# A change to a kernel

A Trainium2 kernel in raw Bass. Each change is traced through the code before it is run; then its result is given, and at the end why.

## The inputs

From the reference program:

~~~python
D_MODEL = 1024
BATCH = 1
SEQ = 256
DEPTH = 1
MIX_WIDTH = D_MODEL
HEAD_DIM = 64
ATTN_WIDTH = MIX_WIDTH // 2
N_ATTN_HEADS = ATTN_WIDTH // HEAD_DIM
CONV_WIDTH = MIX_WIDTH - ATTN_WIDTH
CONV_GROUPS = 8
CONV_KERNEL = 31
MOBA_BLOCK = 256
MOBA_TOPK = 3
Q_CHUNK = 32
N_BUCKETS = 32
MAX_DISTANCE = 1024
FFN_HIDDEN = 2816
FFN_CONV = 3
EPS = 1e-6
NEG = -1e30
kernel_name = "hymba_moba_conformer_convffn_adaln"
_drawn_inputs = setup_inputs
def setup_inputs(seed: int = 0) -> dict:
    key = jax.random.key(seed)
    ks = jax.random.split(key, 20)
    D, F = D_MODEL, FFN_HIDDEN
    n_in = 3 * ATTN_WIDTH + 2 * CONV_WIDTH
    nrm = jax.random.normal
    f32 = jnp.float32
    return {
        "x": nrm(ks[0], (BATCH, SEQ, D), f32),
        "c": nrm(ks[1], (BATCH, D), f32),
        "rel_bias": 0.5 * nrm(ks[2], (N_ATTN_HEADS, N_BUCKETS), f32),
        "ada_w": 0.5 * D ** -0.5 * nrm(ks[3], (DEPTH, D, 6 * D), f32),
        "ada_b": 0.02 * nrm(ks[4], (DEPTH, 6 * D), f32),
        "norm1_g": 1.0 + 0.05 * nrm(ks[5], (DEPTH, D), f32),
        "w_in": D ** -0.5 * nrm(ks[6], (DEPTH, D, n_in), f32),
        "q_norm_g": 1.0 + 0.05 * nrm(ks[7], (DEPTH, HEAD_DIM), f32),
        "k_norm_g": 1.0 + 0.05 * nrm(ks[8], (DEPTH, HEAD_DIM), f32),
        "conv_dw_w": CONV_KERNEL ** -0.5 * nrm(ks[9], (DEPTH, CONV_KERNEL, CONV_WIDTH), f32),
        "conv_dw_b": 0.02 * nrm(ks[10], (DEPTH, CONV_WIDTH), f32),
        "conv_norm_g": 1.0 + 0.05 * nrm(ks[11], (DEPTH, CONV_WIDTH), f32),
        "conv_norm_b": 0.02 * nrm(ks[12], (DEPTH, CONV_WIDTH), f32),
        "w_out": MIX_WIDTH ** -0.5 * nrm(ks[13], (DEPTH, MIX_WIDTH, D), f32),
        "norm2_g": 1.0 + 0.05 * nrm(ks[14], (DEPTH, D), f32),
        "w_up": D ** -0.5 * nrm(ks[15], (DEPTH, D, 2 * F), f32),
        "ffn_dw_w": FFN_CONV ** -0.5 * nrm(ks[16], (DEPTH, FFN_CONV, 2 * F), f32),
        "ffn_dw_b": 0.02 * nrm(ks[17], (DEPTH, 2 * F), f32),
        "w_down": F ** -0.5 * nrm(ks[18], (DEPTH, F, D), f32),
    }
def setup_inputs(seed=0):
    import zlib
    import numpy as np
    out = dict(_drawn_inputs(seed))
    spreads = {}
    factors = {'rel_bias': 2.933,
     'ada_b': 2.775,
     'norm1_g': 6.585,
     'q_norm_g': 8.0,
     'k_norm_g': 8.0,
     'conv_dw_b': 8.0,
     'conv_norm_g': 7.189,
     'conv_norm_b': 29.733,
     'norm2_g': 3.757,
     'ffn_dw_b': 8.0}
    for name, (base, spread) in spreads.items():
        noise = np.random.default_rng([zlib.crc32(name.encode()), seed]).standard_normal(out[name].shape)
        drawn = base * np.exp(spread * noise) if base else spread * noise
        out[name] = __import__('jax').numpy.asarray(drawn.astype(out[name].dtype))
    for name, factor in factors.items():
        out[name] = (out[name] * factor).astype(out[name].dtype)
    return out
~~~

## The kernel

This version passes the check below. Parts that the changes do not touch are left out, as marked.

~~~python
import math
from contextlib import ExitStack
import numpy as np
import concourse.bass as bass
from concourse import mybir
D_MODEL, SEQ = 1024, 256
HEADS, HEAD_DIM = 8, 64
CONV_TAPS, FFN_TAPS = 31, 3
FFN_HIDDEN = 2816
N_BUCKETS, MAX_DISTANCE = 32, 1024
EPS, NEG = 1e-6, -1e30
P = 128
KT = D_MODEL // P
ST = SEQ // P
CT = D_MODEL // 2 // P
FT = FFN_HIDDEN // P
SLOT = 2048
ADA_GROUPS = [(0, 1, 2, 3), (4, 5, 10, 11), (6, 7, 8, 9)]
UP_DOWN = [("up", 0), ("up", 1)]
for _i in range(FT // 2):
# ... lines 21 to 28 stand in the diff
          ("ada", 3), ("ada", 4), ("ada", 5), ("ada", 6), ("ada", 7), ("conv", 2)]
_ada = KT
for _s in [("conv", j) for j in range(FIRST, CT)] + [("qk", j) for j in range(CT)] + [("v", 0), ("v", 1)]:
    if _s not in STREAM:
        STREAM.append(_s)
    for _ in range(ADA_AFTER.get(_s, 0)):
        STREAM.append(("ada", _ada))
# ... lines 36 to 42 stand in the diff
RAW, PARTS = 6, 3
PIECE = SLOT // 4
COLS = {}
_at = 0
for _name, _n in [("c", KT), ("norm1_g", KT), ("norm2_g", KT), ("sh1_b", KT), ("sc1_b", KT), ("sh2_b", KT),
                  ("sc2_b", KT), ("conv_w", CT * CONV_TAPS), ("conv_b", CT), ("gn_g", CT), ("gn_b", CT),
                  ("ffn_w", 2 * FT * FFN_TAPS), ("ffn_b", 2 * FT), ("q_g", 1), ("k_g", 1)]:
    COLS[_name] = (_at, _n)
    _at += _n
# ... lines 52 to 58 stand in the diff
    nf = np.maximum(d, 1).astype(np.float32)
    large = exact + (np.log(nf / np.float32(exact)) / np.float32(math.log(MAX_DISTANCE / exact))
# ... lines 61 to 63 left out
def hymba_layer(nc, stream, x_t, x_rows, cols_in, ada_b_gates, rel_bias, out):
# ... lines 65 to 68 left out
    with ctx:
        def sb(name, shape, dt=f32):
            return ctx.enter_context(nc.sbuf_tensor(name, shape, dt))
        def sem(name):
            return ctx.enter_context(nc.semaphore(name))
        bank = [ctx.enter_context(nc.psum_tensor(f"bank{i}", [P, 512], f32)) for i in range(8)]
# ... lines 75 to 78 left out
        xmod = sb("xmod", [P, KT, SEQ])
        act_hi = sb("act_hi", [P, KT, SEQ], f32r)
        act_lo = sb("act_lo", [P, KT, SEQ], f32r)
        xr = sb("xr", [P, ST, D_MODEL])
        gate = sb("gate", [P, 2, D_MODEL])
        cols = sb("cols", [P, N_COLS])
        silu_c = sb("silu_c", [P, KT])
        gates_b = sb("gates_b", [P, 512])
        mod_rows = sb("mod_rows", [P, 512])
        scale = sb("scale", [P, 2, KT])
# ... lines 89 to 91 left out
        ident = sb("ident", [P, P])
        ones = sb("ones", [P, P])
        half_mean = sb("half_mean", [P, P])
        to_group = sb("to_group", [P, 8, 16])
        from_group = sb("from_group", [16, 8, P])
        pick = sb("pick", [P, 1])
        table = sb("table", [HEADS, N_BUCKETS])
        bias_rows = sb("bias_rows", [HEADS, 384])
        bias = sb("bias", [P, HEADS, SEQ])
        glu_gate = sb("glu_gate", [P, 2, SEQ])
        glu = sb("glu", [P, CT, SEQ + CONV_TAPS - 1])
        conv = sb("conv", [P, CT, SEQ])
        gn_stat = sb("gn_stat", [P, ST * 8])
# ... lines 105 to 111 stand in the diff
        q_gain = sb("q_gain", [P, 1])
        v = gate[:, 1, :].rearrange("p (t n) -> p t n", t=ST)
        prob = sb("prob", [P, 3, 384])
        prob_t = sb("prob_t", [P, 2, 384])
        peak = sb("peak", [P, 2 * HEADS])
        npeak = sb("npeak", [P, 2 * HEADS])
        total = sb("total", [P, 2 * HEADS])
        rtotal = sb("rtotal", [P, 2 * HEADS])
# ... lines 120 to 133 left out
        raw_ready = [sem(f"raw_ready{i}") for i in range(RAW)]
        cols_ready, xt_left, xt_right, xr_ready = (sem(s) for s in ("cols_ready", "xt_left", "xt_right", "xr_ready"))
        gates_b_ready, table_ready = sem("gates_b_ready"), sem("table_ready")
        rows_filled, rows_stored, bias_ready = sem("rows_filled"), sem("rows_stored"), sem("bias_ready")
        norm1_copied, norm1_turned, norm1_read, norm1_scale = (
            sem(s) for s in ("norm1_copied", "norm1_turned", "norm1_read", "norm1_scale"))
        pool_step, ones_ready, consts_ready = sem("pool_step"), sem("ones_ready"), sem("consts_ready")
        ada_used, w_used = sem("ada_used"), sem("w_used")
        hi_piece, lo_piece = sem("hi_piece"), sem("lo_piece")
# ... lines 143 to 149 stand in the diff
        sig_ready, glu_ready = sem("sig_ready"), sem("glu_ready")
        tap = sem("tap")
        qk_raw, qk_sq_ready, qk_ssq, qk_std, qk_inverted, qk_turned, qk_rs, qk_bc, qk_normed = (
            sem(s) for s in ("qk_raw", "qk_sq_ready", "qk_ssq", "qk_std", "qk_inverted", "qk_turned", "qk_rs", "qk_bc", "qk_normed"))
        v_ready, rinv_ready, xhat_ready, mixed = sem("v_ready"), sem("rinv_ready"), sem("xhat_ready"), sem("mixed")
        scores, biased, peaked, exped, inverted, normed, turned, turned_copied, attended, att_hi, att_lo = (
            sem(s) for s in ("scores", "biased", "peaked", "exped", "inverted", "normed", "turned", "turned_copied",
                             "attended", "att_hi", "att_lo"))
        gn_mean, gn_centred, gn_sq, gn_ssq, gn_std, gn_inverted, gn_turned, gn_rs, gn_bc, gn_scaled, gn_silu, mix_hi, mix_lo = (
            sem(s) for s in ("gn_mean", "gn_centred", "gn_sq", "gn_ssq", "gn_std", "gn_inverted", "gn_turned", "gn_rs", "gn_bc", "gn_scaled",
# ... lines 160 to 165 left out
        out_part, out_ready, out_left, stored = sem("out_part"), sem("out_ready"), sem("out_left"), sem("stored")
        def col(name, i=0):
            a, _ = COLS[name]
# ... lines 169 to 172 left out
        def slot(kind, i):
            return raw[:, AT[kind, i] % RAW, :]
        def arrived(eng, kind, i):
            n = AT[kind, i]
            eng.wait_ge(raw_ready[n % RAW], 16 * (n // RAW + 1))
# ... lines 178 to 190 stand in the diff
            sp.dma_start(xt[:, 0:KT // 2, :], x_t[:, 0:KT // 2, :]).then_inc(xt_left, 16)
            sp.dma_start(xt[:, KT // 2:, :], x_t[:, KT // 2:, :]).then_inc(xt_right, 16)
            sp.dma_start(cols[:, :], cols_in).then_inc(cols_ready, 16)
            for n, (kind, i) in enumerate(STREAM):
                if n >= RAW:
                    k0, i0 = STREAM[n - RAW]
                    if k0 == "ada":
                        sp.wait_ge(ada_used, i0 + 1)
                    else:
                        sp.wait_ge(lo_done, SP_AT[k0, i0] + 1)
                sp.dma_start(raw[:, n % RAW, :], stream[n]).then_inc(raw_ready[n % RAW], 16)
                if (kind, i) == ("v", 1):
# ... lines 203 to 209 stand in the diff
            for i in range(2 * ST - 1):
                sp.wait_ge(out_ready, i + 1)
# ... lines 212 to 216 left out
        def _(pool):
# ... lines 218 to 247 left out
            def fill_rows(some):
                for b, lo, hi in some:
                    n = hi - lo + 1
                    nc.gpsimd.tensor_copy(bias_rows[:, P - 1 + lo:P + hi],
                                          table[:, b:b + 1].to_broadcast([HEADS, n])).then_inc(rows_filled, 1)
            for k in range(POOL_LOWS):
# ... lines 254 to 257 left out
                nc.gpsimd.tensor_tensor(act_lo[:, k, :], xmod[:, k, :], act_hi[:, k, :].bitcast(f32),
                                        ALU.subtract).then_inc(xn_lo_pool, 1)
            fill_rows(buckets[27:])
# ... lines 261 to 267 stand in the diff
            for t in range(ST):
                pool.wait_ge(x2_part, 2 * t + 1)
                nc.gpsimd.tensor_tensor(xr[:, t, 0:512], xr[:, t, 0:512], tmp[:, 2 * t, :], ALU.add).then_inc(x2_left, 1)
            for k in range(1, KT, 2):
                pool.wait_ge(xn2_hi, k + 1)
                nc.gpsimd.tensor_tensor(act_lo[:, k, :], xt[:, k, :], act_hi[:, k, :].bitcast(f32),
                                        ALU.subtract).then_inc(xn2_lo_pool, 1)
            pool.wait_ge(out_part, 2 * ST)
# ... lines 276 to 278 left out
        def _(act):
            def split_hi(m):
                if m >= len(SPLIT):
                    return
                arrived(act, *SPLIT[m])
                if m >= PARTS:
                    act.wait_ge(w_used, m - PARTS + 1)
                nc.scalar.activation(w_hi[:, m % PARTS, :], slot(*SPLIT[m]), ACT.Copy).then_inc(hi_done, 1)
# ... lines 287 to 326 left out
            def qk_raw_out(j):
                act.wait_ge(w_used, SP_AT["qk", j] + 1)
                nc.scalar.activation(qk[:, j, :], bank[j % 2][:, :], ACT.Copy).then_inc(qk_raw, 1)
                if j >= 2:
                    act.wait_ge(qk_ssq, j - 1)
                nc.scalar.activation(qk_sq[:, j % 2, :], bank[j % 2][:, :], ACT.Square).then_inc(qk_sq_ready, 1)
            def after(m):
                kind, i = SPLIT[m]
                if kind == "conv":
                    conv_gate(i)
# ... lines 337 to 342 stand in the diff
            for m in range(SP_AT["v", 1] + 1):
                if m >= 1:
                    after(m - 1)
                if 1 <= m <= SP_AT["v", 1] - 2:
                    split_hi(m + 2)
            def exps(h):
                for t, (a, b, _) in enumerate(ROWS):
# ... lines 350 to 353 left out
            def turn_copy(h):
# ... lines 355 to 357 left out
                nc.scalar.activation(prob_t[:, h % 2, :], bank[2][:, 0:384], ACT.Copy).then_inc(turned_copied, 1)
            def att_hi_part(j):
                act.wait_ge(attended, 2 * j + 2)
# ... lines 361 to 368 stand in the diff
                    nc.scalar.activation(xmod[:, CT + j, :], conv[:, j, :], ACT.Silu, bias=col("gn_b", j)).then_inc(gn_silu, 1)
            nc.scalar.activation(half2[:, 0:1], eps[:, :], ACT.Exp)
            act.wait_ge(w_used, SP_AT["v", 1] + 1)
            for t in range(ST):
                nc.scalar.activation(v[:, t, :], bank[4 + t][:, :], ACT.Copy).then_inc(v_ready, 1)
            exps(0)
            for h in range(HEADS):
                if h % 2 == 0 and h >= 2:
                    att_hi_part(h // 2 - 1)
                if h + 1 < HEADS:
# ... lines 379 to 390 stand in the diff
                t = i // 2
                if i == 2 * ST - 1:
                    act.wait_ge(x2_half, t + 1)
                    act.wait_ge(x2_sq_last, 1)
                    nc.scalar.activation(rms2[:, t:t + 1], ssq2[:, i:i + 1], ACT.Sqrt, scale=1.0 / D_MODEL,
# ... lines 396 to 413 left out
            for k in range(KT):
                act.wait_ge(x2_turned, k - k % 2 + 2)
                nc.scalar.activation(xt[:, k, :], bank[k // 2][:, (k % 2) * SEQ:(k % 2) * SEQ + SEQ], ACT.Identity,
                                     scale=scale[:, 1, k:k + 1], bias=shift[:, 1, k:k + 1]).then_inc(xn2_full, 1)
            split_hi(SP_AT["up", 2])
            def tap_two(t):
# ... lines 420 to 422 left out
                for g in range(2):
                    nc.scalar.activation(ug[:, t % 2, g, :], bank[4 + 2 * (t % 2) + g][:, 0:SEQ], ACT.Identity,
                                         scale=col("ffn_w", (g * FT + t) * FFN_TAPS + 2),
# ... lines 426 to 447 left out
        def _(dve):
            def split_lo(m):
                if m >= len(SPLIT):
                    return
                dve.wait_ge(hi_done, m + 1)
                arrived(dve, *SPLIT[m])
                if m >= PARTS:
                    dve.wait_ge(w_used, m - PARTS + 1)
                nc.vector.tensor_tensor(w_lo[:, m % PARTS, :], slot(*SPLIT[m]),
                                        w_hi[:, m % PARTS, :].bitcast(f32), ALU.subtract).then_inc(lo_done, 1)
# ... lines 458 to 473 left out
            def xn_low(k):
                dve.wait_ge(xn_full, k + 1)
                dve.wait_ge(xn_hi, k + 1)
                nc.vector.tensor_tensor(act_lo[:, k, :], xmod[:, k, :], act_hi[:, k, :].bitcast(f32),
                                        ALU.subtract).then_inc(xn_lo, 1)
            def norm1_columns(k):
                dve.wait_ge(norm1_turned, k + 1)
                columns = bank[6 + k % 2]
                nc.vector.tensor_tensor(shift[:, 0, k:k + 1], columns[:, 2 * k:2 * k + 1], col("sh1_b", k), ALU.add)
                nc.vector.tensor_tensor(scale[:, 0, k:k + 1], columns[:, 2 * k + 1:2 * k + 2], col("sc1_b", k),
                                        ALU.add).then_inc(norm1_read, 1)
                dve.wait_ge(norm1_read, k + 1)
# ... lines 486 to 497 stand in the diff
                                        cols_of("sc2_b").rearrange("p (q j) -> p q j", q=2), ALU.add).then_inc(mod_cols_read, 1)
                dve.wait_ge(mod_cols_read, 1)
                nc.vector.scalar_tensor_tensor(scale[:, 1, :], scale[:, 1, :], 1.0, cols_of("norm2_g"), ALU.add,
                                               ALU.mult).then_inc(mod_cols_read, 1)
                dve.wait_ge(mod_cols_read, 2)
            for k in range(KT):
                nc.vector.tensor_tensor(xt[:, k, :], xt[:, k, :], rinv[:, :], ALU.mult).then_inc(xhat_ready, 1)
# ... lines 505 to 517 left out
            def taps(n):
                for n_tap in range(done_taps[0], min(done_taps[0] + n, len(TAPS))):
                    j, i = TAPS[n_tap]
                    if glus[0] <= j:
                        return
                    w = col("conv_w", j * CONV_TAPS + i)
                    if i == 0:
                        dve.wait_ge(glu_ready, j + 1)
                        nc.vector.tensor_scalar(conv_sum(j), glu[:, j, 0:SEQ], w, col("conv_b", j), ALU.mult,
# ... lines 527 to 534 stand in the diff
                kind, j = SPLIT[m]
                if kind == "conv":
                    dve.wait_ge(sig_ready, j + 1)
                    nc.vector.tensor_tensor(glu[:, j, CONV_TAPS - 1:], bank[4 + j if j < FIRST else j % 2][:, SEQ:2 * SEQ],
                                            glu_gate[:, j % 2, :], ALU.mult).then_inc(glu_ready, 1)
                    glus[0] += 1
            dve.wait_ge(consts_ready, 1)
            for m in range(SP_AT["v", 0] + 1):
                if m >= 1:
# ... lines 544 to 556 stand in the diff
                    dve.wait_ge(gn_bc, j // 2 + 1)
                    half = slice((j % 2) * SEQ, (j % 2) * SEQ + SEQ)
                    nc.vector.scalar_tensor_tensor(conv[:, j, :], conv[:, j, :], col("gn_g", j),
                                                   bank[GN_BANK[j // 2]][:, half], ALU.mult, ALU.mult).then_inc(gn_scaled, 1)
            def mix_parts():
                for j in range(CT):
                    dve.wait_ge(gn_silu, j + 1)
                    nc.vector.tensor_copy(act_hi[:, CT + j, :], xmod[:, CT + j, :]).then_inc(mix_hi, 1)
                for j in range(CT):
                    dve.wait_ge(mix_hi, j + 1)
                    nc.vector.tensor_tensor(act_lo[:, CT + j, :], xmod[:, CT + j, :], act_hi[:, CT + j, :].bitcast(f32),
                                            ALU.subtract).then_inc(mix_lo, 1)
            def qk_normalise(j):
                dve.wait_ge(qk_bc, j + 1)
# ... lines 571 to 591 stand in the diff
                    dve.wait_ge(turned, h - 2)
                for t, (a, b, c) in enumerate(ROWS):
                    n = 2 * h + t
                    nc.vector.tensor_tensor_reduce(prob[:, h % 3, a:b], bank[h % 2][:, a:b], bias[:, h, SEQ - 1 - c::-1],
                                                   1.0, 2 * NEG, ALU.add, ALU.max, peak[:, n:n + 1]).then_inc(biased, 1)
                dve.wait_ge(biased, 2 * h + 2)
                nc.vector.tensor_scalar(npeak[:, 2 * h:2 * h + 2], peak[:, 2 * h:2 * h + 2], -1.0, None,
                                        ALU.mult).then_inc(peaked, 1)
            def normalise(h):
# ... lines 601 to 603 left out
                for t, (a, b, _) in enumerate(ROWS):
                    n = 2 * h + t
                    last = nc.vector.tensor_scalar(prob[:, h % 3, a:b], prob[:, h % 3, a:b], rtotal[:, n:n + 1], None,
                                                   ALU.mult)
                last.then_inc(normed, 1)
            def att_lo_part(j):
                dve.wait_ge(att_hi, j + 1)
                nc.vector.tensor_tensor(act_lo[:, j, :], bank[3][:, 0:SEQ], act_hi[:, j, :].bitcast(f32),
                                        ALU.subtract).then_inc(att_lo, 1)
            dve.wait_ge(bias_ready, 16)
            add_bias(0)
# ... lines 615 to 645 stand in the diff
                nc.vector.reciprocal(rinv2[:, t:t + 1], rms2[:, t:t + 1]).then_inc(x2_rs, 1)
                dve.wait_ge(x2_rs, t + 1)
                nc.vector.tensor_scalar(diag[:, t, :], ident[:, :], rinv2[:, t:t + 1], None, ALU.mult).then_inc(x2_diag, 1)
            def gated_mixer(i):
                half = slice((i % 2) * 512, (i % 2) * 512 + 512)
                dve.wait_ge(mixed, i + 1)
                nc.vector.tensor_tensor(tmp[:, i, :], bank[OUT_BANK + i][:, :], gate[:, 0, half], ALU.mult).then_inc(x2_part, 1)
            for t in range(ST):
# ... lines 654 to 658 left out
                nc.vector.tensor_tensor(xr[:, t, 512:], xr[:, t, 512:], tmp[:, 2 * t + 1, :], ALU.add).then_inc(x2_right, 1)
            dve.wait_ge(x2_right, ST)
# ... lines 661 to 667 stand in the diff
                if k % 2 == 1:
                    dve.wait_ge(xn2_hi, k)
                    nc.vector.tensor_tensor(act_lo[:, k - 1, :], xt[:, k - 1, :], act_hi[:, k - 1, :].bitcast(f32),
                                            ALU.subtract).then_inc(xn2_lo, 1)
# ... lines 672 to 721 left out
        def _(pe):
# ... lines 723 to 734 left out
                pe.wait_ge(hi_done, m + 1)
# ... lines 736 to 750 stand in the diff
                last.then_inc(mod_cols_ready, 1)
            def keep_clock(n, to):
                for _ in range(n):
                    nc.tensor.transpose(bank[to][:, 0:P], ident[:, :], ident[:, :])
            pe.wait_ge(ones_ready, 1)
            for _ in range(8):
                nc.tensor.matmul(bank[3][:, 0:P], ones[:, :], ones[:, :], start=True, stop=True)
# ... lines 758 to 825 left out
            def pair(m, to):
                for c in range(2):
                    for k in range(KT):
                        last = product(bank[to][:, c * SEQ:(c + 1) * SEQ], weights(m, k * 2 * P + c * P, P),
# ... lines 830 to 839 stand in the diff
                pe.wait_ge(glu_ready, j - 1)
                pair(m, j % 2)
                later_ada(("conv", j))
            def qk_squares(j):
                pe.wait_ge(qk_sq_ready, j + 1)
                for t in range(ST):
                    for part in range(2):
# ... lines 847 to 857 left out
            for j in range(CT):
                m = SP_AT["qk", j]
                ready(m)
                if j < 2:
                    pe.wait_ge(glu_ready, CT - 1 + j)
                else:
                    pe.wait_ge(qk_sq_ready, j - 1)
                pair(m, j % 2)
                if j >= 1:
                    qk_squares(j - 1)
# ... lines 868 to 903 stand in the diff
                    if c % 2 == 1:
                        last.then_inc(gn_bc, 1)
            def v_half(i, t):
                m = SP_AT["v", i]
                ready(m)
                for k in range(KT // 2):
                    kk = i * KT // 2 + k
# ... lines 911 to 939 stand in the diff
                    last = nc.tensor.matmul(bank[h % 2][:, a:b], qk[r, j, t * P:(t + 1) * P], qk[r, j, SEQ:SEQ + b - a],
                                            start=True, stop=True)
                last.then_inc(scores, 1)
            def head_turn(h):
# ... lines 944 to 949 stand in the diff
                last.then_inc(turned, 1)
            def head_values(h):
                pe.wait_ge(turned_copied, h + 1)
                r = slice(64 * (h % 2), 64 * (h % 2) + 64)
                if h % 2 == 0 and h >= 2:
                    pe.wait_ge(att_lo, h // 2)
                nc.tensor.matmul(bank[3][r, 0:SEQ], v[:, 0, h * 64:(h + 1) * 64], prob_t[:, h % 2, 0:SEQ],
# ... lines 957 to 966 stand in the diff
                if k >= CT:
                    pe.wait_ge(mix_lo, k - CT + 1)
                else:
                    pe.wait_ge(att_lo, k + 1)
                for b in banks:
                    t, n = b // 2, b % 2
                    last = product(bank[OUT_BANK + b][:, :], acts(k, t * P, P),
                                   weights(m, (i % 2) * D_MODEL + n * 512, 512), i == 0, i == KT - 1)
# ... lines 975 to 1020 stand in the diff
                    out_part(7, [b]).then_inc(mixed, 1)
# ... lines 1022 to 1028 stand in the diff
                pe.wait_ge(x2_diag, t + 1)
                pe.wait_ge(x2_left, t + 1)
                pe.wait_ge(x2_right, t + 1)
                for k in range(KT):
                    last = nc.tensor.matmul(bank[k // 2][:, (k % 2) * SEQ + t * P:(k % 2) * SEQ + (t + 1) * P],
                                            xr[:, t, k * P:(k + 1) * P], diag[:, t, :], start=True, stop=True)
# ... lines 1035 to 1057 left out
            def up(t):
# ... lines 1059 to 1086 left out
def _layout(x, c, rel_bias, ada_w, ada_b, norm1_g, w_in, q_norm_g, k_norm_g, conv_dw_w, conv_dw_b, conv_norm_g,
# ... lines 1088 to 1095 left out
    ada = a["ada_w"][0].reshape(KT, P, 12, 512)
# ... lines 1097 to 1153 left out
~~~

## The check

Each version is built for the chip and then run in the instruction-level simulator with its race detector on. The run must end, and the outputs must be finite and agree with the reference within bounds. A version can fail by a data race, a semaphore race, a deadlock, NaN or inf, wrong values, a read of memory that it has not written, or a refusal by the build. The simulator fills memory that was never written with NaN and refuses most reads of bytes that still belong to an earlier tile. The race detector takes semaphore waits and drains, with what follows from them, as order. Queue order serves between TensorE's matmuls and transposes, except in the row-tile case below; on another engine it does not order a compute instruction's write after an earlier compute instruction's read, whatever the distance. It also counts as data races, when nothing orders them, two engines on one PSUM bank and 32-partition quadrant, reads included; two matmuls from different row tiles of one tiling mode into one bank and quadrant; and two Pool instructions in which different Q7 cores both read or both write the same 16 partitions, the cores being counted from each operand's start partition. A wait on an engine's compute instruction covers its earlier compute instructions. Most reads of SBUF or PSUM bytes last written under another tensor's name are refused, padding included.

## Change 1, to the kernel above

~~~diff
--- before.py
+++ after.py
@@ -21,8 +21,11 @@
     if _i + 1 < FT // 2:
         UP_DOWN += [("up", 2 * _i + 2), ("up", 2 * _i + 3)]
     UP_DOWN += [("down", _i)]
-ADA_AFTER = {("conv", 2): 1, ("conv", 3): 1, ("qk", 0): 1, ("qk", 1): 1, ("qk", 2): 1, ("qk", 3): 2}
-ADA_AT_HEAD = (2, 2, 1)
+ADA_AFTER = {("conv", 2): 2, ("conv", 3): 2, ("qk", 0): 2, ("qk", 1): 2, ("qk", 2): 2, ("qk", 3): 2}
+ADA_IN_V = (1, 1)
+ADA_AT_HEAD = (1, 1)
+TAPS_A_TILE = 13
+TAPS_AT_HEAD = (2, 8, 6)
 SHARED_K = 3
 FIRST = 2
 STREAM = [("ada", 0), ("conv", 0), ("ada", 1), ("ada", 2), ("conv", 1),
@@ -36,7 +39,7 @@
         _ada += 1
 ADA_LATE = range(_ada, 3 * KT)
 STREAM += [("ada", n) for n in ADA_LATE] + [("out", j) for j in range(4)] + UP_DOWN
-OUT_TILES = [0, 1, 4, 5, 6, 7, 2, 3]
+OUT_TILES = list(range(KT))
 SPLIT = [x for x in STREAM if x[0] != "ada"]
 AT = {x: n for n, x in enumerate(STREAM)}
 SP_AT = {x: m for m, x in enumerate(SPLIT)}
@@ -52,7 +55,6 @@
 N_COLS = _at
 TAPS = [(t, i) for p in (0, 2) for i in range(CONV_TAPS) for t in (p, p + 1)]
 PAIR_TAPS = (len(TAPS) // 2, len(TAPS))
-CONV_BANK = (7, 3)
 def bucket_ranges():
     d = np.arange(SEQ)
     exact = N_BUCKETS // 2
@@ -105,7 +107,7 @@
         gn_inv = sb("gn_inv", [P, ST * 8])
         gn_rstd = sb("gn_rstd", [8, SEQ])
         qk = sb("qk", [P, CT, 2 * SEQ])
-        qk_sq = gate[:, 0, :].rearrange("p (a b) -> p a b", a=2)
+        qk_sq = xr[:, 0, :].rearrange("p (a b) -> p a b", a=2)
         qk_stat = sb("qk_stat", [P, ST * 16])
         qk_inv = sb("qk_inv", [P, ST * 16])
         qk_rstd = sb("qk_rstd", [16, SEQ])
@@ -143,7 +145,7 @@
         hi_done, lo_done = sem("hi_done"), sem("lo_done")
         silu_c_ready, xsq_left, xsq_right, ssq_ready, rms_ready = (
             sem(s) for s in ("silu_c_ready", "xsq_left", "xsq_right", "ssq_ready", "rms_ready"))
-        mod_done, mod_rows_ready, mod_cols_ready = sem("mod_done"), sem("mod_rows_ready"), sem("mod_cols_ready")
+        mod_rows_ready, mod_cols_ready = sem("mod_rows_ready"), sem("mod_cols_ready")
         mod_cols_read = sem("mod_cols_read")
         gate_bc, gate_ready, gate2_ready = sem("gate_bc"), sem("gate_ready"), sem("gate2_ready")
         xn_full, xn_hi, xn_lo, xn_lo_pool = (sem(s) for s in ("xn_full", "xn_hi", "xn_lo", "xn_lo_pool"))
@@ -178,13 +180,15 @@
         def parts(m):
             return w_hi[:, m % PARTS, :], w_lo[:, m % PARTS, :]
         def conv_sum(j):
-            return bank[CONV_BANK[j // 2]][:, (j % 2) * SEQ:(j % 2) * SEQ + SEQ]
+            return conv[:, j, :]
         POOL_LOWS = 5
         ROWS = [(0, P, P), (P, 384, 0)]
-        GN_BANK = (6, 5)
+        QK_BANK = (0, 1, 3, 2)
         OUT_BANK = 4
-        HIGH_AT_HEAD = {0: SP_AT["out", 0], 2: SP_AT["out", 1], 4: SP_AT["out", 2], 5: SP_AT["out", 3], 6: SP_AT["up", 0]}
-        LOW_AT_HEAD = {1: SP_AT["out", 0], 4: SP_AT["out", 1], 5: SP_AT["out", 2], 6: SP_AT["out", 3], 7: SP_AT["up", 0]}
+        GN_BANK = (1, 0)
+        gn_area = bank[3][:, SEQ:2 * SEQ]
+        HIGH_AT_HEAD = {0: SP_AT["out", 0], 2: SP_AT["out", 1], 4: SP_AT["out", 2], 5: SP_AT["out", 3]}
+        LOW_AT_HEAD = {0: SP_AT["out", 0], 3: SP_AT["out", 1], 5: SP_AT["out", 2], 6: SP_AT["out", 3]}
         block = ctx.enter_context(nc.Block())
         @block.sync
         def _(sp):
@@ -203,7 +207,7 @@
                     sp.wait_ge(rows_stored, 16)
                     sp.dma_start(bias[:, :, :], bass.AP(toeplitz_rows.tensor, 0, [[1, P], [384, HEADS], [1, SEQ]])
                                  ).then_inc(bias_ready, 16)
-                if (kind, i) == ("qk", 3):
+                if (kind, i) == ("conv", 3):
                     sp.dma_start(gates_b[:, :], ada_b_gates).then_inc(gates_b_ready, 16)
                 if (kind, i) == ("up", 0):
                     sp.dma_start(xr[:, :, :], x_rows).then_inc(xr_ready, 16)
@@ -261,7 +265,7 @@
             pool.wait_ge(rows_filled, 2 + len(buckets))
             pool.dma_start(toeplitz_rows, bias_rows[:, :]).then_inc(rows_stored, 16)
             for g in range(2):
-                pool.wait_ge(gn_centred, g + 1)
+                pool.wait_ge(gn_centred, 1 if g == 0 else 3)
                 nc.gpsimd.tensor_tensor(xmod[:, 2 * g:2 * g + 2, :], conv[:, 2 * g:2 * g + 2, :],
                                         conv[:, 2 * g:2 * g + 2, :], ALU.mult).then_inc(gn_sq, 1)
             pool.wait_ge(xr_ready, 16)
@@ -337,6 +341,9 @@
                 elif kind == "qk":
                     qk_raw_out(i)
                     if i == CT - 1:
+                        for n, b in enumerate((3, 5)):
+                            act.wait_ge(gate_bc, n + 1)
+                            nc.scalar.activation(gate[:, 0, n * 512:n * 512 + 512], bank[b][:, :], ACT.Copy).then_inc(gate_ready, 1)
                         act.wait_ge(qk_ssq, CT)
                         nc.scalar.activation(qk_stat[:, :], bank[6][:, 0:ST * 16], ACT.Sqrt, scale=1.0 / HEAD_DIM,
                                              bias=eps[:, :]).then_inc(qk_std, 1)
@@ -361,8 +368,14 @@
                 nc.scalar.activation(act_hi[:, j, :], bank[3][:, 0:SEQ], ACT.Copy).then_inc(att_hi, 1)
             def gn_deviation():
                 act.wait_ge(gn_ssq, 1)
-                nc.scalar.activation(gn_stat[:, :], bank[6][:, 0:ST * 8], ACT.Sqrt, scale=1.0 / 64,
+                nc.scalar.activation(gn_stat[:, :], bank[0][:, 0:ST * 8], ACT.Sqrt, scale=1.0 / 64,
                                      bias=eps[:, :]).then_inc(gn_std, 1)
+            def mod_rows_out():
+                act.wait_ge(ada_used, 3 * KT)
+                nc.scalar.activation(mod_rows[:, :], bank[7][:, :], ACT.Copy).then_inc(mod_rows_ready, 1)
+            def gn_rstd_out():
+                act.wait_ge(gn_turned, 1)
+                nc.scalar.activation(gn_rstd[:, :], bank[0][0:8, SEQ:2 * SEQ], ACT.Copy).then_inc(gn_rs, 1)
             def gn_swish():
                 for j in range(CT):
                     act.wait_ge(gn_scaled, j + 1)
@@ -379,12 +392,16 @@
                     exps(h + 1)
                 turn_copy(h)
                 if h == 1:
+                    mod_rows_out()
+                elif h == 6:
                     gn_deviation()
-                if h == 4:
-                    gn_swish()
+                elif h == 7:
+                    gn_rstd_out()
                 if h in HIGH_AT_HEAD:
                     split_hi(HIGH_AT_HEAD[h])
             att_hi_part(CT - 1)
+            gn_swish()
+            split_hi(SP_AT["up", 0])
             nc.scalar.activation(half2[:, 0:1], eps[:, :], ACT.Sqrt)
             split_hi(SP_AT["up", 1])
             for i in range(2 * ST):
@@ -486,12 +503,9 @@
                 nc.vector.scalar_tensor_tensor(scale[:, 0, k:k + 1], scale[:, 0, k:k + 1], 1.0, col("norm1_g", k), ALU.add,
                                                ALU.mult).then_inc(norm1_scale, 1)
                 dve.wait_ge(norm1_scale, k + 1)
-            def mod_rows_out():
-                dve.wait_ge(mod_done, 2)
-                nc.vector.tensor_copy(mod_rows[:, :], bank[7][:, :]).then_inc(mod_rows_ready, 1)
             def norm2_columns():
                 dve.wait_ge(mod_cols_ready, 1)
-                turned_rows = bank[4][:, :].rearrange("p (j q r) -> p q j r", j=4, q=4)
+                turned_rows = bank[7][:, :].rearrange("p (j q r) -> p q j r", j=4, q=4)
                 nc.vector.tensor_tensor(shift[:, 1, :].rearrange("p (q j) -> p q j", q=2), turned_rows[:, 0:2, :, 0],
                                         cols_of("sh2_b").rearrange("p (q j) -> p q j", q=2), ALU.add)
                 nc.vector.tensor_tensor(scale[:, 1, :].rearrange("p (q j) -> p q j", q=2), turned_rows[:, 2:4, :, 0],
@@ -527,8 +541,7 @@
                                                 ALU.add).then_inc(tap, 1)
                     else:
                         dve.wait_ge(tap, TAPS.index((j, i - 1)) + 1)
-                        to = conv_sum(j) if i < CONV_TAPS - 1 else conv[:, j, :]
-                        nc.vector.scalar_tensor_tensor(to, glu[:, j, i:i + SEQ], w, conv_sum(j),
+                        nc.vector.scalar_tensor_tensor(conv_sum(j), glu[:, j, i:i + SEQ], w, conv_sum(j),
                                                        ALU.mult, ALU.add).then_inc(tap, 1)
                     done_taps[0] = n_tap + 1
             def after(m):
@@ -544,13 +557,19 @@
                     after(m - 1)
                 if 1 <= m <= SP_AT["v", 1] - 2:
                     split_lo(m + 2)
-                if 2 <= m:
-                    taps(14)
-            def gn_centre(g):
-                dve.wait_ge(gn_mean, g + 1)
-                dve.wait_ge(tap, PAIR_TAPS[g])
-                both = conv[:, 2 * g:2 * g + 2, :].rearrange("p a b -> p (a b)")
-                nc.vector.tensor_tensor(both, both, bank[GN_BANK[g]][:, :], ALU.subtract).then_inc(gn_centred, 1)
+                if m == SP_AT["qk", 2]:
+                    dve.wait_ge(ada_used, 2 * KT)
+                    dve.wait_ge(gates_b_ready, 16)
+                    nc.vector.tensor_tensor(gates_b[:, :], bank[2][:, :], gates_b[:, :], ALU.add).then_inc(mod_rows_ready, 1)
+                if m >= 2:
+                    taps(TAPS_A_TILE)
+            def gn_centre_pair():
+                dve.wait_ge(gn_mean, 1)
+                both = conv[:, 0:2, :].rearrange("p a b -> p (a b)")
+                nc.vector.tensor_tensor(both, both, bank[6][:, :], ALU.subtract).then_inc(gn_centred, 1)
+            def gn_centre(j):
+                dve.wait_ge(gn_mean, j)
+                nc.vector.tensor_tensor(conv[:, j, :], conv[:, j, :], gn_area, ALU.subtract).then_inc(gn_centred, 1)
             def gn_scale():
                 dve.wait_ge(gn_sq, 2)
                 for j in range(CT):
@@ -571,21 +590,16 @@
                 dve.wait_ge(qk_raw, j + 1)
                 for part, gain in enumerate((q_gain[:, :], col("k_g"))):
                     cut = slice(part * SEQ, (part + 1) * SEQ)
-                    nc.vector.scalar_tensor_tensor(qk[:, j, cut], qk[:, j, cut], gain, bank[j % 2][:, cut], ALU.mult,
+                    nc.vector.scalar_tensor_tensor(qk[:, j, cut], qk[:, j, cut], gain, bank[QK_BANK[j]][:, cut], ALU.mult,
                                                    ALU.mult).then_inc(qk_normed, 1)
             dve.wait_ge(qk_std, 1)
             nc.vector.reciprocal(qk_inv[:, :], qk_stat[:, :]).then_inc(qk_inverted, 1)
-            taps(4)
+            taps(2)
             dve.wait_ge(qk_turned, 1)
             nc.vector.tensor_copy(qk_rstd[:, :], bank[6][0:16, SEQ:2 * SEQ]).then_inc(qk_rs, 1)
-            taps(len(TAPS))
-            qk_normalise(0)
-            qk_normalise(1)
-            dve.wait_ge(mod_done, 1)
-            dve.wait_ge(gates_b_ready, 16)
-            nc.vector.tensor_tensor(gates_b[:, :], bank[2][:, :], gates_b[:, :], ALU.add).then_inc(mod_rows_ready, 1)
-            qk_normalise(2)
-            qk_normalise(3)
+            taps(10)
+            for j in range(CT):
+                qk_normalise(j)
             def add_bias(h):
                 dve.wait_ge(scores, h + 1)
                 if h >= 3:
@@ -615,31 +629,32 @@
             add_bias(1)
             for h in range(HEADS):
                 normalise(h)
-                if h == 4:
-                    gn_scale()
+                if 1 <= h < HEADS - 1:
+                    add_bias(h + 1)
+                if h % 2 == 0 and h >= 2:
+                    att_lo_part(h // 2 - 1)
                 if h == 0:
-                    gn_centre(0)
-                    gn_centre(1)
-                elif h + 1 < HEADS:
-                    add_bias(h + 1)
-                if h in (1, 2):
-                    dve.wait_ge(gate_bc, h)
-                    nc.vector.tensor_copy(gate[:, 0, h * 512 - 512:h * 512], bank[4][:, :]).then_inc(gate_ready, 1)
-                if h == 2:
+                    gn_centre_pair()
+                elif h == 2:
+                    norm2_columns()
+                elif h == 4:
+                    gn_centre(2)
+                elif h == 5:
+                    gn_centre(3)
+                elif h == 6:
                     dve.wait_ge(gn_std, 1)
                     nc.vector.reciprocal(gn_inv[:, :], gn_stat[:, :]).then_inc(gn_inverted, 1)
-                    mod_rows_out()
-                elif h == 3:
-                    dve.wait_ge(gn_turned, 1)
-                    nc.vector.tensor_copy(gn_rstd[:, :], bank[6][0:8, SEQ:2 * SEQ]).then_inc(gn_rs, 1)
-                    norm2_columns()
-                elif h == 5:
-                    mix_parts()
-                if h % 2 == 0 and h >= 2:
-                    att_lo_part(h // 2 - 1)
                 if h in LOW_AT_HEAD:
                     split_lo(LOW_AT_HEAD[h])
+                if h < len(TAPS_AT_HEAD):
+                    taps(TAPS_AT_HEAD[h])
+                elif h == len(TAPS_AT_HEAD):
+                    taps(len(TAPS))
+            gn_scale()
             att_lo_part(CT - 1)
+            mix_parts()
+            split_lo(SP_AT["up", 0])
+            split_lo(SP_AT["up", 1])
             dve.wait_ge(xr_ready, 16)
             def x2_diagonal(t):
                 dve.wait_ge(x2_std, t + 1)
@@ -661,7 +676,6 @@
             nc.vector.tensor_tensor_reduce(out_rows[:, 2 * ST - 1, :], xr[:, ST - 1, 512:], xr[:, ST - 1, 512:], 1.0, 0.0,
                                            ALU.mult, ALU.add, ssq2[:, 2 * ST - 1:]).then_inc(x2_sq_last, 1)
             x2_diagonal(1)
-            split_lo(SP_AT["up", 1])
             for k in range(KT):
                 dve.wait_ge(xn2_full, k + 1)
                 nc.vector.tensor_copy(act_hi[:, k, :], xt[:, k, :]).then_inc(xn2_hi, 1)
@@ -736,15 +750,10 @@
             def ada(n, to):
                 arrived(pe, "ada", n)
                 k = n % KT
-                if n == 2 * KT:
-                    pe.wait_ge(tap, PAIR_TAPS[0])
                 for q in range(4):
                     last = nc.tensor.matmul(bank[to][32 * q:32 * q + 32, :], silu_c[:, k:k + 1].to_broadcast([P, 32]),
                                             slot("ada", n)[:, 512 * q:512 * q + 512], start=(k == 0), stop=(k == KT - 1))
                 last.then_inc(ada_used, 1)
-            def ada_end(groups):
-                pe.wait_ge(ada_used, groups * KT)
-                nc.tensor.transpose(bank[7 if groups == 2 else 5][:, SEQ:SEQ + P], ident[:, :], ident[:, :]).then_inc(mod_done, 1)
             def turn_mod_rows(to):
                 for j in range(4):
                     last = nc.tensor.transpose(bank[to][:, j * P:(j + 1) * P], mod_rows[:, j * P:(j + 1) * P], ident[:, :])
@@ -830,10 +839,12 @@
                                        acts(k, 0, SEQ), k == 0, k == KT - 1)
                 last.then_inc(w_used, 1)
             ada_at = [KT]
+            def late_ada(n):
+                for _ in range(n):
+                    ada(ada_at[0], 2 if ada_at[0] < 2 * KT else 7)
+                    ada_at[0] += 1
             def later_ada(after):
-                for _ in range(ADA_AFTER.get(after, 0)):
-                    ada(ada_at[0], 2)
-                    ada_at[0] += 1
+                late_ada(ADA_AFTER.get(after, 0))
             for j in range(FIRST, CT):
                 m = SP_AT["conv", j]
                 ready(m)
@@ -868,36 +879,44 @@
                 later_ada(("qk", j))
             def qk_spread(j):
                 pe.wait_ge(qk_rs, 1)
-                if j >= 2:
-                    pe.wait_ge(qk_normed, 2 * (j - 1))
+                if j < 2:
+                    pe.wait_ge(qk_sq_ready, CT)
+                elif j == 2:
+                    pe.wait_ge(gate_ready, 2)
                 else:
-                    pe.wait_ge(qk_sq_ready, CT)
+                    pe.wait_ge(mod_rows_ready, 1)
                 for part in range(2):
-                    last = nc.tensor.matmul(bank[j % 2][:, part * SEQ:(part + 1) * SEQ], from_group[:, 4 * part + j, :],
+                    last = nc.tensor.matmul(bank[QK_BANK[j]][:, part * SEQ:(part + 1) * SEQ], from_group[:, 4 * part + j, :],
                                             qk_rstd[:, :], start=True, stop=True)
                 last.then_inc(qk_bc, 1)
-            def gn_means(g):
-                pe.wait_ge(tap, PAIR_TAPS[g])
+            def gn_means_pair():
+                pe.wait_ge(tap, PAIR_TAPS[0])
                 for c in range(2):
-                    last = nc.tensor.matmul(bank[GN_BANK[g]][:, c * SEQ:(c + 1) * SEQ], half_mean[:, :],
-                                            conv[:, 2 * g + c, :], start=True, stop=True)
+                    last = nc.tensor.matmul(bank[6][:, c * SEQ:(c + 1) * SEQ], half_mean[:, :], conv[:, c, :],
+                                            start=True, stop=True)
                 last.then_inc(gn_mean, 1)
+            def gn_mean_of(j):
+                pe.wait_ge(tap, PAIR_TAPS[1])
+                pe.wait_ge(att_lo, 2)
+                nc.tensor.matmul(gn_area, half_mean[:, :], conv[:, j, :], start=True, stop=True).then_inc(gn_mean, 1)
             def gn_squares():
+                pe.wait_ge(biased, 2 * (HEADS - 1))
                 for c in range(CT):
                     pe.wait_ge(gn_sq, c // 2 + 1)
                     for t in range(ST):
                         a = t * 8 + 2 * c
-                        last = nc.tensor.matmul(bank[6][:, a:a + 2], xmod[:, c, t * P:(t + 1) * P],
+                        last = nc.tensor.matmul(bank[0][:, a:a + 2], xmod[:, c, t * P:(t + 1) * P],
                                                 to_group[:, 0, 0:2], start=True, stop=True)
                 last.then_inc(gn_ssq, 1)
             def gn_turn():
                 pe.wait_ge(gn_inverted, 1)
                 for t in range(ST):
-                    last = nc.tensor.transpose(bank[6][0:8, SEQ + t * P:SEQ + (t + 1) * P], gn_inv[:, t * 8:(t + 1) * 8],
+                    last = nc.tensor.transpose(bank[0][0:8, SEQ + t * P:SEQ + (t + 1) * P], gn_inv[:, t * 8:(t + 1) * 8],
                                                ident[:, :])
                 last.then_inc(gn_turned, 1)
             def gn_spread():
                 pe.wait_ge(gn_rs, 1)
+                pe.wait_ge(biased, 2 * HEADS)
                 for c in range(CT):
                     last = nc.tensor.matmul(bank[GN_BANK[c // 2]][:, (c % 2) * SEQ:(c % 2) * SEQ + SEQ],
                                             from_group[0:8, c, :], gn_rstd[:, :], start=True, stop=True)
@@ -911,29 +930,27 @@
                     last = product(bank[4 + t][:, :], acts(kk, t * P, P), weights(m, k * 512, 512),
                                    kk == 0, kk == KT - 1)
                 return last
-            def late_ada(n):
-                for _ in range(n):
-                    ada(ada_at[0], 2 if ada_at[0] < 2 * KT else 7)
-                    ada_at[0] += 1
-                    if ada_at[0] == 2 * KT:
-                        ada_end(2)
+            def spread_gate(n, to):
+                nc.tensor.matmul(bank[to][:, :], ones[32 * n:32 * n + 1, :],
+                                 gates_b[32 * n:32 * n + 1, :], start=True, stop=True,
+                                 tile_position=(32 * n, 0)).then_inc(gate_bc, 1)
+            pe.wait_ge(mod_rows_ready, 1)
+            spread_gate(0, 3)
+            spread_gate(1, 5)
             v_half(0, 0)
             qk_squares(CT - 1)
+            pe.wait_ge(gate_ready, 2)
             v_half(0, 1).then_inc(w_used, 1)
+            late_ada(ADA_IN_V[0])
             qk_turn()
-            if ada_at[0] == 2 * KT:
-                ada_end(2)
-            late_ada(3)
-            qk_spread(0)
-            qk_spread(1)
             v_half(1, 0)
-            late_ada(1)
-            qk_spread(2)
-            qk_spread(3)
+            late_ada(ADA_IN_V[1])
+            for j in range(CT):
+                qk_spread(j)
             v_half(1, 1).then_inc(w_used, 1)
             def head_scores(h):
                 j, r = h // 2, slice(64 * (h % 2), 64 * (h % 2) + 64)
-                pe.wait_ge(qk_normed, max(2 * (j + 1), 2 * CT if h < 2 else 0))
+                pe.wait_ge(qk_normed, max(2 * (j + 1), 2 * (h + 1)))
                 if h >= 2:
                     pe.wait_ge(biased, 2 * (h - 1))
                 for t, (a, b, _) in enumerate(ROWS):
@@ -944,6 +961,8 @@
                 pe.wait_ge(normed, h + 1)
                 if h >= 1:
                     pe.wait_ge(turned_copied, h)
+                else:
+                    pe.wait_ge(qk_normed, 2 * CT)
                 for t in range(3):
                     last = nc.tensor.transpose(bank[2][:, t * P:(t + 1) * P], prob[:, h % 3, t * P:(t + 1) * P],
                                                ident[:, :])
@@ -957,10 +976,6 @@
                                  start=True, stop=False)
                 nc.tensor.matmul(bank[3][r, P:SEQ], v[:, 1, h * 64:(h + 1) * 64], prob_t[:, h % 2, SEQ:384],
                                  start=False, stop=True).then_inc(attended, 1)
-            def spread_gate(n):
-                nc.tensor.matmul(bank[4 if n < 2 else 2 + n][:, :], ones[32 * n:32 * n + 1, :],
-                                 gates_b[32 * n:32 * n + 1, :], start=True, stop=True,
-                                 tile_position=(32 * n, 0)).then_inc(gate_bc, 1)
             def out_part(i, banks=range(2 * ST)):
                 m, k = SP_AT["out", i // 2], OUT_TILES[i]
                 ready(m)
@@ -975,46 +990,42 @@
                 return last
             head_scores(0)
             head_scores(1)
-            gn_means(0)
-            pe.wait_ge(v_ready, ST)
-            gn_means(1)
+            gn_means_pair()
+            late_ada(ADA_AT_HEAD[0])
             for h in range(HEADS):
                 if 1 < h + 1 < HEADS:
                     head_scores(h + 1)
+                if h == 6:
+                    gn_squares()
                 head_turn(h)
                 if h == 0:
-                    spread_gate(0)
-                elif h == 1:
-                    gn_squares()
+                    late_ada(ADA_AT_HEAD[1])
+                    pe.wait_ge(v_ready, ST)
                 elif h == 2:
-                    pe.wait_ge(gate_ready, 1)
-                    spread_gate(1)
+                    pe.wait_ge(mod_rows_ready, 2)
+                    turn_mod_rows(7)
+                    pe.wait_ge(gn_centred, 1)
+                    out_part(0, [0, 1, 2])
                 elif h == 3:
-                    pe.wait_ge(mod_rows_ready, 2)
-                    pe.wait_ge(gate_ready, 2)
-                    turn_mod_rows(4)
-                    keep_clock(7, 5)
+                    pe.wait_ge(mod_cols_read, 2)
+                    out_part(0, [3])
+                elif h == 4:
+                    out_part(1, [0])
+                    gn_mean_of(2)
+                    out_part(1, [1, 2, 3]).then_inc(w_used, 1)
+                    pe.wait_ge(gn_centred, 2)
+                elif h == 5:
+                    gn_mean_of(3)
+                    pe.wait_ge(gn_centred, 3)
+                elif h == 6:
+                    out_part(2)
+                    gn_turn()
+                elif h == 7:
                     gn_spread()
-                elif h == 4:
-                    pe.wait_ge(mod_cols_read, 2)
-                    out_part(0, [0, 3])
-                    pe.wait_ge(gn_scaled, CT)
-                    out_part(0, [1, 2])
-                elif h == 5:
-                    out_part(1).then_inc(w_used, 1)
-                    out_part(2)
-                elif h == 6:
-                    out_part(3).then_inc(w_used, 1)
-                    out_part(4)
-                else:
-                    out_part(5).then_inc(w_used, 1)
-                if h < len(ADA_AT_HEAD):
-                    late_ada(ADA_AT_HEAD[h])
-                    if h == len(ADA_AT_HEAD) - 1:
-                        ada_end(3)
                 head_values(h)
-                if h == 2:
-                    gn_turn()
+            out_part(3).then_inc(w_used, 1)
+            out_part(4)
+            out_part(5).then_inc(w_used, 1)
             for t in range(ST):
                 out_part(6, [2 * t, 2 * t + 1])
                 for b in (2 * t, 2 * t + 1):
@@ -1022,7 +1033,7 @@
             nc.tensor.transpose(bank[3][:, 0:P], ident[:, :], ident[:, :]).then_inc(w_used, 1)
             for n in range(2):
                 pe.wait_ge(x2_part, n + 1)
-                spread_gate(2 + n)
+                spread_gate(2 + n, 4 + n)
             pe.wait_ge(biased, 2 * HEADS)
             pe.wait_ge(att_lo, CT)
             for t in range(ST):
~~~

### Trace

1. Hunks in order.
   - ADA schedule: `ADA_AFTER` is 2 after each of six tiles, with `ADA_IN_V`, `ADA_AT_HEAD` and tap counts.
   - `OUT_TILES` becomes 0..7.
   - `CONV_BANK` goes, and the taps accumulate in SBUF `conv`.
   - `qk_sq` moves from `gate[:, 0]` to `xr[:, 0]`.
   - `mod_done` goes.
   - `QK_BANK=(0,1,3,2)`, `GN_BANK=(1,0)` and `gn_area` (bank 3, columns 256..511) arrive, with new split tables.
   - The `gates_b` load moves to `("conv", 3)`.
   - Pool waits `gn_centred` 1, then 3.
   - ACT takes the gate copies, `mod_rows_out` and `gn_rstd_out`.
   - DVE splits `gn_centre` and reorders the head loop.
   - PE gets new bank choices, a new `head_scores` wait, `spread_gate(n, to)` and a new head loop.

2. ADA counts. The first list holds ada 0..7. Six places of 2 give 8..19, so `ADA_LATE` is 20..23, and `ADA_IN_V` plus `ADA_AT_HEAD` use 1+1+1+1 = 4. With qk3 at stream position p: a18 p+1, a19 p+2, v0 p+3, v1 p+4, a20..a23 p+5..p+8, out0 p+9, up0 p+13. With RAW=6, a20 waits for a17, a21 for qk3's `lo_done`, a22 for a18, a23 for a19 and up0 for a22. Every one of those is consumed earlier on PE, so the loads make progress.

3. Is `xr` overwritten while `qk_sq` is still read? The `x_rows` load follows up0's load, which waited `sp.wait_ge(ada_used, i0 + 1)` with i0 = 22. PE issues ada 22 after `qk_squares(3)`, and a wait on an engine's compute instruction covers its earlier compute instructions. That closes it on the printed lines; any other views of `xr` in lines 120 to 133 are left out.

4. Gate path. DVE at m = 6 waits `ada_used` 16 (ada 15 follows qk1 on PE) and `gates_b_ready`, then increments `mod_rows_ready` to 1. PE waits for 1 and spreads to banks 3 and 5. ACT copies both under `gate_bc`. `v_half(0, 1)` into bank 5 waits `gate_ready` 2, and so does `qk_spread(2)` into bank 3. Could ACT's increment of `mod_rows_ready` satisfy the wait for 1? ACT first waits `ada_used` 24, and ada 20..23 come after that wait in PE's stream, so it cannot. The two spreads use different row tiles but different banks.

5. Taps. m = 2..8 gives 7×13 = 91, then 2 and 10 make 103, heads 0..2 add 16 to make 119, and head 3 finishes at 124. `gn_means_pair` needs 62 and `gn_mean_of` needs 124, the latter from PE head 4 onwards. In-place accumulation is guarded by `dve.wait_ge(tap, ...)`.

6. Bank 3 sharing. `gn_mean_of(2)` waits `att_lo` 2, so the DVE and earlier ACT readers of columns 0..255 are done. PE then waits `gn_centred` 2 before `head_values(4)`. `gn_mean_of(3)` sets the start flag while head 4's finished sum sits in rows 0..63. The Trainium skill's PSUM page states that such a matmul clears the written bits and leaves the data, so head 4's values survive, and head 5 opens its own group.

7. Banks 6 and 7. `out_part(0, [0,1,2])` reaches bank 6 after `gn_centred` 1. Bank 7 holds ada 16..23, is copied by ACT, turned after `mod_rows_ready` 2, read by DVE, and only then receives `out_part(0, [3])` after `mod_cols_read` 2. Both transitions are ordered.

8. The new scores wait: `pe.wait_ge(qk_normed, max(2 * (j + 1), 2 * (h + 1)))`, with j = h // 2. By hand:
   - h=0: max(2,2) = 2
   - h=1: max(2,4) = 4
   - h=2: max(4,6) = 6
   - h=3: max(4,8) = 8
   - h=4: max(6,10) = 10
   - h=7: max(8,16) = 16

   For heads 0 and 1 this frees banks 0 and 1 correctly.

9. How high does `qk_normed` go? `qk_normalise(j)` loops over two parts, each with `.then_inc(qk_normed, 1)`, and is called by `for j in range(CT)`. CT = 1024 // 2 // 128 = 4, so the total is 8. The new `head_turn` line `pe.wait_ge(qk_normed, 2 * CT)` treats 8 as the complete count too. No other printed line increments it. Does anything cap the wait? The `max` only raises it. The replaced expression had `2 * CT if h < 2 else 0`, which never passed 8.

10. Following it: at loop h = 3 PE evaluates `if 1 < h + 1 < HEADS: head_scores(h + 1)`, which is `head_scores(4)` and waits for 10. The count stands at 8 for ever, so PE stops there. `head_turn(3)` is never issued. DVE finishes `normalise(3)` and `add_bias(4)` then waits for `scores` 5, which PE would have supplied. ACT stops in `exps(4)`, whose input needs that bias step. SP waits for `lo_done` values that never come.

11. Does anything fail sooner? The PE path up to there (`head_scores(0..3)`, `gn_means_pair`, ada 22 and 23, `turn_mod_rows(7)`, `out_part(0, [0,1,2])`) met only closed waits in steps 3 to 7. `head_turn(0)` waits for 8, so bank 2 is free of `qk_normalise(3)` and bank 3 of `qk_normalise(2)`.

12. Remaining places. `gn_squares` waits `biased` 14 before using bank 0, and `gn_spread` waits `biased` 16 before bank 1. Pool's second square waits `gn_centred` 3, the last of 1+1+1. out3's splits need `w_used` 11, given at PE head 4. These orders are sound on paper, but PE never gets that far.

13. Weighing: the wait for 10 on a semaphore that stops at 8 is certain on every schedule, and no race or bad read was found ahead of it. The forecast is a hang at `head_scores(4)`.

Verdict before the run: it deadlocks (chance of passing: 3 in 100).

### Result

The version deadlocked.

~~~text
DeadlockException: Deadlock detected!
simulate(): machine quiescent with 10 timeline(s) still parked — deadlock:
  Core 0: PE is stuck at I-2738 (EventSemaphore, just before kernel.py:957): qk_normed (Sem154) is 8 and must be >= 10. Everything found on this core that adds to it has run; DVE I-1218 (TensorScalarPtr, kernel.py:593) is the last in program order.
  Core 0: ACT is stuck at I-465 (Activation, kernel.py:359): peaked (Sem161) is 4 and must be >= 5. DVE I-1312 (TensorScalarPtr, kernel.py:612) would add 1, but comes 5 instructions after I-1308, where DVE is stuck; 3 more instructions would add to it.
  Core 0: SP is stuck at I-136 (DMACopy, kernel.py:205): lo_done (Sem127) is 11 and must be >= 12. DVE I-1316 (TensorTensor, kernel.py:473) would add 1, but comes 7 instructions after I-1308, where DVE is stuck; 35 more instructions would add to it.
  Core 0: DVE is stuck at I-1308 (EventSemaphore, just before kernel.py:609): scores (Sem159) is 4 and must be >= 5. PE I-2740 (Matmult, kernel.py:957) would add 1, but comes 2 instructions after I-2738, where PE is stuck; 3 more instructions would add to it.
  Core 0: PL is stuck at I-295 (TensorTensor, kernel.py:269): gn_centred (Sem171) is 1 and must be >= 3. DVE I-1341 (TensorTensor, kernel.py:572) would add 1, but comes 23 instructions after I-1308, where DVE is stuck; 1 more ins
~~~

## Trying a fix

Steps 8 to 10 found it: PE is stuck at I-2738 because `head_scores(4)` asks `qk_normed` for 10 while DVE's total is 8. ACT, SP, DVE and Pool follow from it; the message breaks off at Pool. The new `2 * (h + 1)` needs a cap at `2 * CT`.

~~~diff
--- before.py
+++ after.py
@@ -951,5 +951,5 @@
             def head_scores(h):
                 j, r = h // 2, slice(64 * (h % 2), 64 * (h % 2) + 64)
-                pe.wait_ge(qk_normed, max(2 * (j + 1), 2 * (h + 1)))
+                pe.wait_ge(qk_normed, min(2 * (h + 1), 2 * CT))
                 if h >= 2:
                     pe.wait_ge(biased, 2 * (h - 1))
~~~

The waits become 2, 4, 6 and then 8, all reachable. None is below the `2 * (j + 1)` that the operands need, and heads 0 and 1 still free banks 0 and 1. The later head loop now runs for the first time: its counts for `att_lo`, `gn_centred`, `biased` and `w_used` close on paper, so the remaining risk is a race in left-out lines or in sharing of banks 0 and 3. Chance of passing: 84 in 100.

The patched version passed the check.

The patched version passed, so the cap cures the fault; it was not run on a chip. The wait for 6 at head 2 exceeds the 4 that its operands need, but adds no order: `biased` 2 comes after all four `qk_normalise` calls on DVE. The patch gives up nothing of the change, and the printed lines show no other place to mend. The pass covers the later head loop as a whole, and no hunk was tested alone.

## Why change 1 failed

The rule that decides the case is that a `wait_ge` above the highest count that a semaphore ever reaches never passes; it follows from the code. The replaced line asked for the full count at heads 0 and 1 and for `2 * (j + 1)` afterwards, so it could not pass that count. The Trainium skill's page on debugging hangs lists unsatisfiable semaphore waits as a usual cause of kernel hangs, so a chip would hang too (not run).

The trace in hindsight. The forecast was right, by the true cause. Steps 8 to 10 decided it, and they hold. Step 2 is loose in one place: the wait for qk3 is on `lo_done`, which DVE increments in `split_lo`, so that slot is not freed by PE; the order still holds. The recounts of ada 20..23, of 119 taps before head 3 and of `w_used` 11 hold. Step 3 marked its dependence on left-out views of `xr`. The failing run passed none of the places of step 12; only Pool reached one and parked there. The patched version, which differs only in the wait, passes the same check, so in the simulator those later orders and the sharing of banks 0, 1 and 3 raised nothing; on a chip they are not run.

To carry over. When a wait's threshold is rewritten as a formula in the loop index, evaluate it for every trip up to the last and compare the largest value with the sum of all the increments that the semaphore ever receives.
